# Score products of the windowed attention: PSUM layout, matmul order and contraction depth for the low key part, with the matching bias read and the tensor engine's block loop written out

A Trainium2 kernel in raw Bass, reviewed for correctness before it was run.

## The reference

~~~python
import jax, jax.numpy as jnp
from jax import lax
import numpy as np
D_MODEL = 1024
BATCH = 1
SEQ = 512
DEPTH = 1
D_CONV = D_MODEL
CONV_WIDTH = 3
HEAD_DIM = 64
N_HEADS = D_MODEL // HEAD_DIM
N_KV_HEADS = N_HEADS // 8
GROUP = N_HEADS // N_KV_HEADS
WINDOW = 128
BLOCK = 128
N_BUCKETS = 32
MAX_DISTANCE = 128
D_FF = 4 * D_MODEL
EPS = 1e-6
NEG_INF = -1e30
Q_COLS = N_HEADS * HEAD_DIM
KV_COLS = N_KV_HEADS * HEAD_DIM
IN_COLS = 3 * D_CONV + Q_COLS + 2 * KV_COLS + 2 * D_MODEL
SPLITS = (D_CONV, 2 * D_CONV, 3 * D_CONV,
          3 * D_CONV + Q_COLS,
          3 * D_CONV + Q_COLS + KV_COLS,
          3 * D_CONV + Q_COLS + 2 * KV_COLS,
          3 * D_CONV + Q_COLS + 2 * KV_COLS + D_MODEL)
kernel_name = "hybrid_conv_swa_gated_block"
def rmsnorm(x, g):
    xf = x.astype(jnp.float32)
    y = xf * lax.rsqrt(jnp.mean(xf * xf, axis=-1, keepdims=True) + EPS)
    return (y * g.astype(jnp.float32)).astype(x.dtype)
def t5_causal_bucket(dist):
    n = np.maximum(dist, 0)
    max_exact = N_BUCKETS // 2
    ratio = np.log(np.maximum(n, max_exact).astype(np.float32) / max_exact) / np.log(MAX_DISTANCE / max_exact)
    large = max_exact + (ratio * (N_BUCKETS - max_exact)).astype(np.int32)
    large = np.minimum(large, N_BUCKETS - 1)
    return np.where(n < max_exact, n, large).astype(np.int32)
def short_conv(u, w):
    c = u.shape[-1]
    return lax.conv_general_dilated(
        u, w[:, None, :].astype(u.dtype), window_strides=(1,),
        padding=[(CONV_WIDTH - 1, 0)],
        dimension_numbers=("NWC", "WIO", "NWC"),
        feature_group_count=c)
def sliding_window_attention(q, k, v, sinks, rel_bias):
    b, t = q.shape[0], q.shape[1]
    nb = t // BLOCK
    qb = q.reshape(b, nb, BLOCK, N_KV_HEADS, GROUP, HEAD_DIM)
    pad = ((0, 0), (BLOCK, 0), (0, 0), (0, 0))
    kp = jnp.pad(k, pad).reshape(b, nb + 1, BLOCK, N_KV_HEADS, HEAD_DIM)
    vp = jnp.pad(v, pad).reshape(b, nb + 1, BLOCK, N_KV_HEADS, HEAD_DIM)
    kb = jnp.concatenate([kp[:, :-1], kp[:, 1:]], axis=2)
    vb = jnp.concatenate([vp[:, :-1], vp[:, 1:]], axis=2)
    s = jnp.einsum("bnqkgd,bnskd->bnkgqs", qb, kb).astype(jnp.float32) * (HEAD_DIM ** -0.5)
    qi = np.arange(BLOCK)[:, None]
    kj = np.arange(2 * BLOCK)[None, :]
    dist = qi + BLOCK - kj
    in_window = (dist >= 0) & (dist < WINDOW)
    bias = rel_bias.astype(jnp.float32)[t5_causal_bucket(dist)]
    bias = jnp.transpose(bias, (2, 0, 1)).reshape(N_KV_HEADS, GROUP, BLOCK, 2 * BLOCK)
    key_pos = np.arange(nb)[:, None] * BLOCK + kj - BLOCK
    mask = in_window[None] & (key_pos >= 0)[:, None, :]
    s = jnp.where(mask[:, None, None], s + bias, NEG_INF)
    sink = jnp.broadcast_to(sinks.astype(jnp.float32).reshape(N_KV_HEADS, GROUP, 1, 1),
                            s.shape[:-1] + (1,))
    p = jax.nn.softmax(jnp.concatenate([s, sink], axis=-1), axis=-1)[..., :-1]
    o = jnp.einsum("bnkgqs,bnskd->bnqkgd", p.astype(vb.dtype), vb)
    return o.reshape(b, t, N_HEADS * HEAD_DIM)
def setup_inputs(seed: int = 0) -> dict:
    key = jax.random.key(seed)
    ks = jax.random.split(key, 14)
    f32 = jnp.float32
    nrm = lambda k, shape, scale: jax.random.normal(k, shape, f32) * scale
    return {
        "x": nrm(ks[0], (BATCH, SEQ, D_MODEL), 1.0),
        "attn_norm_g": 1.0 + nrm(ks[1], (DEPTH, D_MODEL), 0.05),
        "w_in": nrm(ks[2], (DEPTH, D_MODEL, IN_COLS), D_MODEL ** -0.5),
        "conv_w": nrm(ks[3], (DEPTH, CONV_WIDTH, D_CONV), CONV_WIDTH ** -0.5),
        "w_conv_out": nrm(ks[4], (DEPTH, D_CONV, D_MODEL), D_CONV ** -0.5),
        "attn_sinks": nrm(ks[5], (DEPTH, N_HEADS), 0.5),
        "rel_bias": nrm(ks[6], (N_BUCKETS, N_HEADS), 0.5),
        "w_attn_out": nrm(ks[7], (DEPTH, Q_COLS, D_MODEL), Q_COLS ** -0.5),
        "w_o": nrm(ks[8], (DEPTH, D_MODEL, D_MODEL), D_MODEL ** -0.5),
        "mlp_norm_g": 1.0 + nrm(ks[9], (DEPTH, D_MODEL), 0.05),
        "w_up": nrm(ks[10], (DEPTH, D_MODEL, D_FF), D_MODEL ** -0.5),
        "w_down": nrm(ks[11], (DEPTH, D_FF, D_MODEL), D_FF ** -0.5),
        "final_norm_g": 1.0 + nrm(ks[12], (D_MODEL,), 0.05),
    }
def reference(x, attn_norm_g, w_in, conv_w, w_conv_out, attn_sinks, rel_bias, w_attn_out, w_o,
              mlp_norm_g, w_up, w_down, final_norm_g):
    b, t, _ = x.shape
    for l in range(DEPTH):
        h = rmsnorm(x, attn_norm_g[l])
        proj = h @ w_in[l]
        u_b, u_c, u_x, q, k, v, g_conv, g_attn = jnp.split(proj, SPLITS, axis=-1)
        y_conv = (u_b * short_conv(u_c * u_x, conv_w[l])) @ w_conv_out[l]
        attn = sliding_window_attention(
            q.reshape(b, t, N_HEADS, HEAD_DIM),
            k.reshape(b, t, N_KV_HEADS, HEAD_DIM),
            v.reshape(b, t, N_KV_HEADS, HEAD_DIM),
            attn_sinks[l], rel_bias)
        y_attn = attn @ w_attn_out[l]
        mixed = jax.nn.sigmoid(g_conv) * y_conv + jax.nn.sigmoid(g_attn) * y_attn
        x = x + mixed @ w_o[l]
        h2 = rmsnorm(x, mlp_norm_g[l])
        x = x + jnp.square(jax.nn.relu(h2 @ w_up[l])) @ w_down[l]
    return rmsnorm(x, final_norm_g)
_drawn_inputs = setup_inputs
def setup_inputs(seed=0):
    import zlib
    import numpy as np
    out = dict(_drawn_inputs(seed))
    spreads = {}
    factors = {'attn_sinks': 8.0}
    for name, (base, spread) in spreads.items():
        noise = np.random.default_rng([zlib.crc32(name.encode()), seed]).standard_normal(out[name].shape)
        drawn = base * np.exp(spread * noise) if base else spread * noise
        out[name] = __import__('jax').numpy.asarray(drawn.astype(out[name].dtype))
    for name, factor in factors.items():
        out[name] = (out[name] * factor).astype(out[name].dtype)
    return out
~~~

## The kernel before

This version passed the check below.

Parts that the change does not touch are left out, as marked.

~~~python
from contextlib import ExitStack
import numpy as np
import concourse.bass as bass
from concourse import mybir
F32 = mybir.dt.float32
F32R = mybir.dt.float32r
ALU = mybir.AluOpType
ACT = mybir.ActivationFunctionType
P = 128
D = 1024
T = 512
KT = D // P
TB = T // P
HEADS, KV, HD = 16, 2, 64
QUADS = 4
WINDOW, BUCKETS, MAX_DIST = 128, 32, 128
FF = 4 * D
EPS, NEG = 1e-6, -1e30
SCALE = HD ** -0.5
COL_B, COL_C, COL_X, COL_Q = 0, D, 2 * D, 3 * D
COL_KV = 4 * D
COL_GC = COL_KV + 2 * KV * HD
COL_GA = COL_GC + D
SC = 256
S_KV = 0
S_MIX = 1
S_OUT = S_MIX + 3 * 4
STAGES = 13
GC, GA, CO, AO, WO = range(5)
M1, N2, M6, M5, M7, M3, N4 = range(7)
MOVING = ("B11", "B21", "T2", "T1", "T3", "B22", "T4")
H_SUMS = {M6: 0, M5: 1, M7: 2, M3: 3}
H_HIGHS = {M7: 0, M6: 1, M5: 2, M3: 3}
LATE_TILES = (0, 4, 1, 5, 2, 6, 3, 7)
KV_ORDER = (0, 1, 4, 5, 2, 6, 3, 7)
# ... lines 36 to 53 left out
KINDS = (["kv"] + ["c", "x", "b"] * 4)
FREES = {"kv": "AD", "c": "AA", "x": "DD", "b": "DD"}
# ... lines 56 to 61 left out
PARTED = [CO, AO] + list(range(WO, STAGES, 2))
# ... lines 63 to 70 left out
PART_SLOTS = (3, 4, 0, 1, 2, 0, 4) + (1, 2, 0, 4, 1, 2, 0) + (4, 1, 2, 0, 1, 2, 0)
# ... lines 72 to 88 left out
def home_of(s, name):
# ... lines 90 to 98 left out
    return {"B11": 0, "B22": 1, "T2": 2}[name] if s < WO else {"B11": 7, "B22": 1, "T2": 8}[name]
def frees(engine, half, t):
    return sum(FREES[KINDS[x]][half] == engine for x in range(t + 1))
class Pass:
# ... lines 103 to 117 left out
def build(nc, x, attn_norm_g, w_in, conv_w, w_conv_out, attn_sinks, rel_bias, w_attn_out, w_o,
          mlp_norm_g, w_up, w_down, final_norm_g, out):
    ctx = ExitStack()
    with ctx:
# ... lines 122 to 170 left out
        BUF = 4 * 2048
# ... lines 172 to 183 left out
        h2_a11, h2_a12, h2_a21, h2_a22 = (place(n, [P, 4, 2 * P], offset=o) for n, o in (
            ("h2_a11", h2_at[M5]), ("h2_a12", h2_at[M3]), ("h2_a21", h2_at[M7]), ("h2_a22", h2_at[N4] + BUF // 2)))
        hs_at = [qa_at + 2 * BUF, qa_at + 3 * BUF, two[3], two_at + 4 * KV * T + 4 * 8 * 2 * P]
        hs_hi = [place(f"hs_hi{i}", [P, 4, 2 * P], F32R, offset=o) for i, o in enumerate(hs_at)]
        hs_lo = [place(f"hs_lo{i}", [P, 4, 2 * P], F32R, offset=o + BUF // 2) for i, o in enumerate(hs_at)]
        hs_sum = [place(f"hs_sum{i}", [P, 4, 2 * P], offset=two[2] + BUF // 2 if i == 1 else o + BUF // 2)
                  for i, o in enumerate(hs_at)]
        hs_part = place("hs_part", [P, 4, 2 * P], offset=hs_at[0])
        pr_at = two_at + 4 * KV * T
        q_at = {M1: ring[4], N2: ring[5], M6: pr_at, M5: one_at + BUF, M7: one[2], M3: ring[1], N4: pr_at}
        ql_at = {**q_at, M1: ring[0], N2: one_at, M6: ring[0]}
# ... lines 195 to 200 left out
        pcol = place("pcol", [P, 5 * KT])
        rbt = place("rbt", [HEADS, BUCKETS])
        rrow_at = top[0]
        prow = place("prow", [5 * KT, P])
        ext = place("ext", [HEADS, 3 * P])
        rrow = place("rrow", [P, T], offset=rrow_at)
        vdif = place("vdif", [P, TB - 1, KV * HD], offset=rrow_at)
        sink = place("sink", [P, HEADS])
        eps = place("eps", [P, 1])
        ssq = place("ssq", [P, TB])
# ... lines 211 to 222 left out
        bias_rows = nc.dram_tensor("bias_rows", (HEADS, 3 * P), F32)
        h_sums = nc.dram_tensor("h_sums", (4, 2, P, 8 * P), F32)
        pair = [ctx.enter_context(nc.psum_tensor(f"pair{i}", [P, 2, T], F32)) for i in range(4)]
        bank = [pair[i // 2][:, i % 2, :] for i in range(8)]
        def region(s, i):
            chain, n2 = ((0, 1), (3, 0), (1, 3), (0, 1))[s] if s < WO else (0, 1) if is_up(s) else (1, 3)
            other = 3 if s == WO else 2
            return {N2: 2 if s == WO else n2, M5: other, M3: other}.get(i, chain)
        B_SC, B_PT, B_PV, B_VT = 2, 4, 6, 3
        B_KV, B_TILE = 2, 2
        Q_REGION = {N2: 0, M5: 2, M3: 2}
        def sem(name):
            return ctx.enter_context(nc.semaphore(name))
# ... lines 236 to 313 left out
        HS = (M7, M6, M5, M3)
        Q_ORDER = (M1, N2, M6, M5, M7, M3, N4)
# ... lines 316 to 336 left out
        def rows_of(b):
            return slice(P * ((b + 2) % TB), P * ((b + 2) % TB) + P)
        CORNERS = ((0, 0), (1, 1), (0, 1), (1, 0))
        def attn_gate(at_):
# ... lines 341 to 352 left out
        def block_values(n, kb):
            t = vnat[:, cols(n, 1), :] if kb else vdif[:, cols(n - 1, 1), :]
            return t.rearrange("p b (g d) -> p (b g) d", g=KV)
        def early(b):
            return 0 if b < 2 else 1
        block = ctx.enter_context(nc.Block())
        @block.sync
        def _(sp):
# ... lines 361 to 402 left out
            sp.wait_ge(q_prod, 8)
            band = bass.AP(bias_rows, 0, [[1, P], [3 * P, HEADS], [1, 2 * P]])
            sp.dma_start(bias[:, :, :], band).then_inc(bias_in, 16)
            sp.wait_ge(q_prod, 12)
# ... lines 407 to 481 left out
        def _(pool):
# ... lines 483 to 488 left out
            pool.wait_ge(x_in[TB - 1], 16)
            with nc.allow_non_contiguous_dma("a table of 32 x 16"):
                pool.dma_start(rbt[:, :], rel_bias.rearrange("b h -> h b")).then_inc(table_in, 16)
            pool.dma_start(sink[:, :], bass.AP(attn_sinks.tensor, 0, [[0, P], [1, HEADS]])).then_inc(table_in, 16)
            def add_q(i, kh, nh, done):
                pool.dma_start(q_raw[i][:, :].rearrange("p (k n) -> p k n", k=4),
# ... lines 495 to 502 left out
            for b in range(BUCKETS):
                dist = np.flatnonzero(bucket == b)
                m0, n = 2 * P - 1 - int(dist[-1]), len(dist)
                g.tensor_copy(ext[:, m0:m0 + n], rbt[:, b:b + 1].to_broadcast([HEADS, n])).then_inc(ext_step, 1)
            for t in (tz[:, :, 0:2],):
                g.memset(t, 0.0).then_inc(zeroed, 1)
# ... lines 509 to 558 left out
            def gain(b):
                pool.wait_ge(ss3_ready, b + 1)
                ch = early(b)
                r = res[:, b, 512 * ch:512 * ch + 512]
                g.tensor_tensor(r, r, gfin[:, 512 * ch:512 * ch + 512], ALU.mult).then_inc(gained, 1)
            pool.wait_ge(gfin_in, 16)
            gain(0)
            gain(1)
        N_ZEROED = 1
        @block.tensor
        def _(pe):
            mm = nc.tensor.matmul
            def transposed_strip(s, step, it, t, tstep, rhs, hooks={}):
                first = first_of(it)
                w = wgt[weight_slot(s + step * first)][:, :, :].rearrange("p c (k n) -> p c k n", k=KT)
                quarters = [(j, e) for j in range(2) for e in range(2)]
                for q, (j, e) in enumerate(quarters):
                    if e == 0 and t + tstep * first > 0:
                        who = FREES[KINDS[t - 1 + tstep * first]][j]
                        wait(pe, (free_act if who == "A" else free_dve)[j],
                             at(lambda v: frees(who, j, v), t - 1, tstep, it))
                    if j == 0:
                        wait(pe, lo_ready, at(lambda v: 2 * v + e + 1, s, step, it))
                    for k in range(4 * e, 4 * e + 4):
                        half = cols(j * P, P)
                        wh, wl = w[:, 0, k, half], w[:, 1, k, half]
                        mm(bank[j][:, :], wh, rhs[:, 0, k, :], start=(k == 0), stop=False)
                        mm(bank[j][:, :], wh, rhs[:, 1, k, :], start=False, stop=False)
                        last = mm(bank[j][:, :], wl, rhs[:, 0, k, :], start=False, stop=(k == KT - 1))
                    if e == 1:
                        last.then_inc(half_ready[j], 1)
                    for f in hooks.get(q, ()):
                        f()
            def scores(n, qd):
                if qd == 0:
                    pe.wait_ge(free_dve[1], 1)
                    wait(pe, qs_ready, 2 * n + 2)
                wait(pe, logits, 4 * n + qd)
                kbs, lo = keys_of(n)
                keys = cols((n + kbs[0] - 1) * P, len(kbs) * P)
                for i in range(4):
                    head = 4 * qd + i
                    acc = bank[B_SC + i // 2][:, 256 * (i % 2) + lo:256 * (i % 2) + 256]
                    q = qs[:, head // 2, head % 2, :]
                    kg = head // (HEADS // KV)
                    mm(acc, q, khi[:, kg, keys], start=True, stop=False)
                    last = mm(acc, q, klo[:, kg, keys], start=False, stop=True)
                last.then_inc(qk_ready, 1)
            def transpose_probs(n, qd):
                wait(pe, p_ready, 4 * n + (qd + 1))
                wait(pe, pt_ready, 4 * n + qd)
                for i in range(4):
                    c = 2 * (i % 2) + i // 2
                    last = nc.tensor.transpose(bank[B_PT][:, c * P:(c + 1) * P], pr[:, qd % 2, i, P:2 * P], ident[:, :])
                last.then_inc(t_ready, 1)
            def values(n, qd):
                wait(pe, pt_ready, 4 * n + (qd + 1))
                if qd == 0:
                    wait(pe, vs_ready, n + 1)
                wait(pe, pv_out, 4 * n + qd)
                kg = qd // 2
                steps = [(kb, part) for kb in reversed(keys_of(n)[0]) for part in range(2)]
                for e, (kb, part) in enumerate(steps):
                    if e == 2:
                        wait(pe, pt_masked, 8 * n + (2 * qd - 6))
                    last = mm(bank[B_PV][:, :], vs[:, kb, kg, :, :].rearrange("p a d -> p (a d)"), pt[:, part, kb, :],
                              start=(e == 0), stop=(e == len(steps) - 1))
                last.then_inc(pv_ready, 1)
            def tile_place(k):
                return bank[B_TILE + k % 4][:, 2 * P * (k // 4):2 * P * (k // 4) + 2 * P]
            def x_transposes(b):
                pe.wait_ge(xn_ready, b + 1)
                for n in range(4):
                    for k in (n, n + 4):
                        last = nc.tensor.transpose(tile_place(k)[:, P * (b % 2):P * (b % 2) + P],
                                                   xn[:, b, k * P:(k + 1) * P], ident[:, :])
                    if b % 2:
                        last.then_inc(xt_ready, 1)
            def idle_transposes(n):
                for _ in range(n):
                    nc.tensor.transpose(bank[KT - 2][:, 3 * P:T], ident[:, :], ident[:, :])
            pe.wait_ge(ident_step, 3)
            idle_transposes(25)
            pe.wait_ge(rows_in, 16 * 3)
            nc.tensor.transpose(bank[KT - 1][:, T - 5 * KT:T], prow[:, :], ident[0:5 * KT, 0:5 * KT]).then_inc(par_t, 1)
            x_transposes(0)
            x_transposes(1)
            idle_transposes(4)
            def q_product(i, between={}):
# ... lines 648 to 651 left out
                else:
                    ahi, alo = (four_of(h[:, part, :, :], *{M1: (0, 0), N2: (0, 1), N4: (1, 1)}[i]) for part in range(2))
                acc = four(Q_REGION.get(i, 3))
                for kind in range(3):
                    w, a_ = ((whi, ahi), (whi, alo), (wlo, ahi))[kind]
# ... lines 657 to 675 left out
                    for k, f in order:
                        if i in (M6, M5) and kind == 0 and (k, f) == (2, 0):
                            pe.wait_ge(q_high, {M6: 8, M5: 10}[i])
                        if early_ and k + 1 > seen:
# ... lines 680 to 685 left out
                            elif k % 2 == 0:
                                pe.wait_ge(q_low, 2 * at_ + k // 2 + 1)
                        last = mm(acc[:, f, :], w[:, k, f * P:(f + 1) * P], a_[:, k, :],
                                  start=(i in (M1, N2, M5) and kind == 0 and k == 0 and f % 2 == 0),
                                  stop=(kind == 2 and k == 3), skip_group_check=True)
                        if kind == 2 and k == 3 and f % 2 == 1:
                            last.then_inc(q_prod, 1)
# ... lines 693 to 698 left out
            def kv_strip():
                w = wgt[weight_slot(S_KV)][:, :, :].rearrange("p c (k n) -> p c k n", k=KT)
                for j in range(2):
                    if j:
                        pe.wait_ge(wide, 4)
                    for at_, k in enumerate(KV_ORDER):
                        if j == 0:
                            pe.wait_ge(lo_ready, k // 4 + 1)
                            pe.wait_ge(h_ready, 8 + max(LATE_TILES.index(k), 1) + 1)
                        half = cols((1 - j) * P, P)
                        wh, wl = w[:, 0, k, half], w[:, 1, k, half]
                        first, end = at_ == 0, at_ == KT - 1
                        acc = bank[B_KV + j][:, :]
                        mm(acc, wh, h[:, 0, k, :], start=first, stop=False)
                        mm(acc, wh, h[:, 1, k, :], start=False, stop=False)
                        last = mm(acc, wl, h[:, 0, k, :], start=False, stop=end)
                    last.then_inc(half_ready[j], 1)
            q_product(M1)
            q_product(N2, {0: late_transposes})
            kv_strip()
            pe.wait_ge(q_c11_base, 1)
            def value_transposes():
                pe.wait_ge(free_act[0], 1)
                pe.wait_ge(free_dve[1], 1)
                for b in range(TB):
                    last = nc.tensor.transpose(bank[B_VT][:, b * P:(b + 1) * P], ty[:, 1, b * P:(b + 1) * P],
                                               ident[:, :])
                last.then_inc(vt_done, 1)
            q_product(M6)
            q_product(M5)
            pe.wait_ge(q_c12_base, 1)
            q_product(M7)
            value_transposes()
            pe.wait_ge(q_c22_base, 1)
            q_product(M3)
            pe.wait_ge(q_c22, 1)
            q_product(N4)
            pe.wait_ge(q_c11, 1)
            def mixer_block(n, it, before):
                def on(f, m, qd):
                    return lambda: f(m, qd)
                prev = before is not None
                transposed_strip(S_MIX, 3, it, S_MIX, 3, h, hooks={
                    1: [on(values, before, 2)] if prev else [],
                    2: [on(scores, n, 0)] + ([on(transpose_probs, before, 3)] if prev else [])})
                transposed_strip(S_MIX + 1, 3, it, S_MIX + 1, 3, h, hooks={
                    0: ([on(values, before, 3)] if prev else []) + [on(scores, n, 1)],
                    2: [on(transpose_probs, n, 0)],
                    3: [on(scores, n, 2)]})
                transposed_strip(S_MIX + 2, 3, it, S_MIX + 2, 3, h, hooks={
                    0: [on(values, n, 0)],
                    1: [on(transpose_probs, n, 1)],
                    2: [on(scores, n, 3)],
                    3: [on(values, n, 1), on(transpose_probs, n, 2)]})
            mixer_block(0, 0, None)
            mixer_block(1, 1, 0)
            with pe.Fori(2, TB) as n:
                mixer_block(n, Pass(n, 2, TB), n - 1)
            def residual_transposes(i, j, r):
                for k in range(4):
                    for b in range(2):
                        last = nc.tensor.transpose(four(r)[:, k, b * P:(b + 1) * P],
                                                   res[:, 2 * i + b, 512 * j + k * P:512 * j + (k + 1) * P], ident[:, :])
                last.then_inc(rt_ready, 1)
            def mixed_transposes(at_, r):
                i, j = CORNERS[at_]
                pe.wait_ge(mix_done, at_ + 1)
                pe.wait_ge(mix_ready, at_) if at_ in (1, 2) else None
                for k in range(4):
                    for b in range(2):
                        c = P * (k % 2)
                        last = nc.tensor.transpose(four(r)[:, k, b * P:(b + 1) * P],
                                                   four_of(mixed, i, j)[:, 2 * b + k // 2, c:c + P], ident[:, :])
                last.then_inc(mix_t, 1)
            def row_transposes():
                pe.wait_ge(rbc_ready, 1)
                pe.wait_ge(h2_raw, 12)
                for b in range(TB):
                    last = nc.tensor.transpose(bank[7][:, b * P:(b + 1) * P], rbc[:, b, :], ident[:, :])
                last.then_inc(rrow_t, 1)
            def weight_parts(s, i):
                n = unit(s, i)
                thi = high[n % 2][:, :].rearrange("p (k n) -> p k n", k=4)
                tlo = home_lo[home_of(s, MOVING[i])][:, :].rearrange("p (k n) -> p k n", k=4)
                return n, thi, tlo
            def up_product(s, i, fresh, between=None):
                n, whi, wlo = weight_parts(s, i)
                acc = four(region(s, i))
                ahi, alo = h2_hi[i], h2_lo[i]
                for kind in range(3):
                    if kind == 0:
                        pe.wait_ge(m_hi, n + 1)
                        if s == WO + 1:
                            pe.wait_ge(h2_split, i + 1)
                    elif kind == 1:
                        if s == WO + 1:
                            pe.wait_ge(h2_ready, i + 1)
                    else:
                        pe.wait_ge(m_lo, n + 1)
                    w, a_ = ((whi, ahi), (whi, alo), (wlo, ahi))[kind]
                    for f in range(4):
                        for k in range(4):
                            last = mm(acc[:, f, :], w[:, k, f * P:(f + 1) * P], a_[:, k, :],
                                      start=(fresh and kind == 0 and k == 0 and f % 2 == 0),
                                      stop=(kind == 2 and k == 3), skip_group_check=True)
                        if kind == 2 and f % 2 == 1:
                            last.then_inc(prod, 1)
                    if between and kind == between[0]:
                        between[1]()
            def product(s, i, fresh, between={}):
# ... lines 809 to 818 left out
                for at_, (b, kind) in enumerate(order):
# ... lines 820 to 838 left out
                    for k in range(4):
                        last = mm(pair[region(s, i)][:, b, :], a_[:, k, b * P:(b + 1) * P], w[:, k, :],
                                  start=(fresh and kind == 0 and k == 0), stop=(kind == 2 and k == 3),
                                  skip_group_check=True)
                    if kind == 2:
                        last.then_inc(prod, 1)
# ... lines 845 to 863 left out
            for s in range(STAGES):
                if is_up(s):
# ... lines 866 to 868 left out
                    else:
                        pe.wait_ge(relu_done, 4 * ((s - WO - 1) // 2))
                    up_product(s, M1, True, between=(1, corner_21) if s == WO + 1 else None)
                    pe.wait_ge(drained, drained_before(s + 1))
                    up_product(s, N2, True)
                    pe.wait_ge(copied, 3 * g + 1)
                    up_product(s, M6, False)
                    if s == WO + 1:
                        pe.wait_ge(h2_raw, 16)
                    up_product(s, M5, True, between=(0, row_transposes) if s == WO + 1 else None)
                    pe.wait_ge(copied, 3 * g + 2)
                    up_product(s, M7, False)
                    pe.wait_ge(copied, 3 * g + 3)
                    up_product(s, M3, False)
                    pe.wait_ge(summed, summed_no(s, 2))
                    up_product(s, N4, False)
                    continue
                if s < WO:
# ... lines 887 to 890 left out
                    elif s == AO:
                        pe.wait_ge(gate_done, 5)
                    product(s, M1, True)
                    if s == GC:
                        pe.wait_ge(logits, QUADS * TB)
                    product(s, N2, s == GC, between={4: last_values_2} if s == GC else {})
                    pe.wait_ge(copied, copied_no(s, 1))
                    product(s, M6, False, between={2: last_values_3} if s == GC else {})
                    if s > GC:
                        pe.wait_ge(summed, summed_no(s - 1, 3))
                    product(s, M5, True)
                    pe.wait_ge(copied, copied_no(s, 2))
                    if s == AO:
                        mixed_transposes(0, 3)
                    product(s, M7, False)
                    pe.wait_ge(copied, copied_no(s, 3))
                    product(s, M3, False)
                    pe.wait_ge(summed, summed_no(s, 2))
                    product(s, N4, False, between={1: mixed_corner_22} if s == AO else {})
                    continue
                base_ = drained_before(s)
                more = 1 if s == STAGES - 1 else 0
                pe.wait_ge(weighed, 1) if s == WO else pe.wait_ge(summed, summed_no(s - 1, 1))
                product(s, M1, True, between={2: mixed_corner_12, 4: mixed_corner_21} if s == WO else {})
                if s == WO:
                    pe.wait_ge(mix_ready, 3)
# ... lines 917 to 919 left out
                pe.wait_ge(drained, base_ + 1) if s > WO else None
                product(s, M6, False)
                if s == WO:
                    pe.wait_ge(mix_ready, 4)
                    pe.wait_ge(drained, 1)
                    residual_transposes(0, 0, 0)
                pe.wait_ge(summed, summed_no(s - 1, 3))
                product(s, M5, True)
                pe.wait_ge(drained, base_ + 2 + more)
                product(s, M7, False)
                pe.wait_ge(drained, base_ + 3 + more)
                product(s, M3, False)
                pe.wait_ge(drained, base_ + 4 + more)
                if s == WO:
                    pe.wait_ge(h2_raw, 4)
                    residual_transposes(1, 1, 0)
                product(s, N4, False, between={2: corner_12} if s == WO else {})
        @block.scalar
        def _(act):
# ... lines 939 to 985 left out
            def tile_of(k):
                return bank[B_TILE + k % 4][:, 2 * P * (k // 4):2 * P * (k // 4) + 2 * P]
            def tile_high(half, at_, k):
                act.wait_ge(xt_ready, 4 * half + k % 4 + 1)
                a(h[:, 0, k, cols(2 * P * half, 2 * P)], tile_of(k), ACT.Copy, scale=pcol[:, g1 + k:g1 + k + 1]
                  ).then_inc(h_hi, 1)
            def tile_whole(at_, k):
# ... lines 993 to 1031 left out
            act.wait_ge(half_ready[0], 1)
            a(ty[:, 1, :], bank[B_KV][:, :], ACT.Copy).then_inc(free_act[0], 1)
            sum_high(M6)
            q_high_t2()
# ... lines 1036 to 1040 left out
            act.wait_ge(half_ready[1], 1)
            for kg in range(KV):
                for up in range(2):
                    a(khi[HD * up:HD * up + HD, kg, :], bank[B_KV + 1][HD * kg:HD * kg + HD, :], ACT.Copy,
                      scale=SCALE).then_inc(k_hi, 1)
            q_copy(1, 1, M5, q_c22_base)
# ... lines 1047 to 1054 left out
            def stage_queries(n):
# ... lines 1056 to 1058 left out
                for par in range(2):
                    half = slice(HD * par, HD * par + HD)
                    a(qs[half, :, par, ::-1], qa[half, :, cols(n * P, P)], ACT.Copy).then_inc(qs_hi, 1)
            def stage_values(n):
                if isinstance(n, int):
# ... lines 1064 to 1074 left out
            def probs_hi(n, qd):
                wait(act, pv_ready, 4 * n + qd)
                wait(act, t_ready, 4 * n + (qd + 1))
                a(pt[:, 0, 1, :], bank[B_PT][:, :], ACT.Copy).then_inc(pt_hi, 1)
            def lo_share(n, qd):
                wait(act, pv_ready, 4 * n + (qd + 1))
                a(pv_low[:, :], bank[B_PV][HD:2 * HD, :], ACT.Copy).then_inc(low_out, 1)
            def high_part(s, i):
                n, name = unit(s, i), MOVING[i]
# ... lines 1084 to 1094 left out
                a(high[n % 2][:, :], home_raw[home_of(s, name)][:, :], ACT.Copy).then_inc(m_hi, 1)
            def mixer_block(n, it, before):
                if before is not None:
                    probs_hi(before, 2)
# ... lines 1099 to 1102 left out
                for j in range(2):
                    act.wait_ge(half_ready[j], at(lambda v: v + 1, S_MIX, 3, it))
                    a(ta[:, j, :], bank[j][:, :], ACT.Copy).then_inc(free_act[j], 1)
                    if j == 0 and before is not None:
                        probs_hi(before, 3)
# ... lines 1108 to 1126 left out
                exponentials(n, 3)
            mixer_block(0, 0, None)
            with act.Fori(1, TB - 1) as n:
                mixer_block(n, Pass(n, 1, TB - 1), n - 1)
            mixer_block(TB - 1, TB - 1, TB - 2)
            def gate(s, at_):
                i, j = CORNERS[at_]
# ... lines 1134 to 1320 left out
            for s in range(WO + 1, STAGES, 2):
# ... lines 1322 to 1345 left out
                if first:
                    act.wait_ge(rrow_t, 1)
                    a(rrow[:, :], bank[7], ACT.Copy).then_inc(rrow_ready, 1)
                    h2_high(M3)
                    h2_high(N4)
# ... lines 1351 to 1408 left out
        def _(dve):
# ... lines 1410 to 1432 left out
            def tile_of(k):
                return bank[B_TILE + k % 4][:, 2 * P * (k // 4):2 * P * (k // 4) + 2 * P]
            def tile_high(k):
                dve.wait_ge(xt_ready, k + 1)
                v.tensor_scalar(h[:, 0, k, 0:2 * P], tile_of(k), pcol[:, g1 + k:g1 + k + 1], None, ALU.mult
                                ).then_inc(h_hi, 1)
            def tile_low(half, at_, k):
                if half:
                    dve.wait_ge(h_hi, 8 + 2 * (at_ // 2) + 2)
                    if at_ < 2:
                        dve.wait_ge(wide, 2)
                else:
                    dve.wait_ge(h_hi, at_ + 1)
                t = cols(2 * P * half, 2 * P)
                v.scalar_tensor_tensor(out=h[:, 1, k, t], in0=tile_of(k), scalar=pcol[:, g1 + k:g1 + k + 1],
                                       in1=f32(h[:, 0, k, t]), op0=ALU.mult, op1=ALU.subtract).then_inc(h_ready, 1)
# ... lines 1449 to 1452 left out
            dve.wait_ge(par_t, 1)
            v.tensor_copy(pcol[:, :], bank[KT - 1][:, T - 5 * KT:T]).then_inc(par_ready, 1)
            scale_x(1)
            dve.wait_ge(par_ready, 1)
# ... lines 1457 to 1517 left out
            h_s1()
            q_low_part(M6)
            sum_low(M5)
            q_add(0, 0, N2, q_c11_base, q_c11, ALU.add)
            q_low_part(M5)
            sum_low(M7)
            q_low_part(M7)
            h_s4()
            for kg in range(KV):
                src = slice(HD * kg, HD * kg + HD)
                dve.wait_ge(k_hi, 2 * kg + 2)
                for up in range(2):
                    i = v.scalar_tensor_tensor(out=klo[HD * up:HD * up + HD, kg, :], in0=bank[B_KV + 1][src, :],
                                               scalar=SCALE, in1=f32(khi[src, kg, :]), op0=ALU.mult,
                                               op1=ALU.subtract)
            i.then_inc(free_dve[1], 1)
            sum_low(M3)
            q_low_part(M3)
            q_add(1, 1, M7, q_c22_base, q_c22, ALU.subtract)
            dve.wait_ge(vt_done, 1)
            v.tensor_copy(vnat[:, :, :], bank[B_VT][:, :].rearrange("p (b n) -> p b n", b=TB)).then_inc(v_ready, 1)
            q_low_part(N4)
            q_add(0, 1, M3, q_c12_base, q_c12, ALU.add)
            lo_chunks(S_MIX)
            def stage_queries(n):
                for par in range(2):
                    half, other = slice(HD * par, HD * par + HD), slice(HD - HD * par, 2 * HD - HD * par)
                    wait(dve, qs_hi, 2 * n + (par + 1))
                    v.tensor_tensor(qs[other, :, par, ::-1], qa[half, :, cols(n * P, P)], f32(qs[half, :, par, ::-1]),
                                    ALU.subtract).then_inc(qs_ready, 1)
            def stage_values(n):
                wait(dve, vs_hi, n + 1)
                for kb in keys_of(n)[0]:
                    i = v.tensor_tensor(vs[:, kb, :, 1, :], block_values(n, kb), f32(vs[:, kb, :, 0, :]), ALU.subtract)
                i.then_inc(vs_ready, 1)
            def add_bias(n, qd):
                wait_apart(dve, qk_ready, 4 * n + (qd + 1))
                _, lo = keys_of(n)
                for i in range(4):
                    head = 4 * qd + i
                    i_ = v.tensor_tensor_reduce(
                        out=pr[:, qd % 2, i, lo:2 * P],
                        in0=bank[B_SC + i // 2][:, 256 * (i % 2) + lo:256 * (i % 2) + 256],
                        in1=bias[:, head, lo:2 * P], scale=1.0, scalar=sink[:, head:head + 1], op0=ALU.add,
                        op1=ALU.max, accum_out=top_m[:, qd % 2, i:i + 1])
                i_.then_inc(logits, 1)
                wait(dve, logits, 4 * n + (qd + 1))
                v.tensor_scalar(neg_m[:, qd % 2, :], top_m[:, qd % 2, :], -1.0, None, ALU.mult)
                i_ = v.tensor_tensor(snk_d[:, qd % 2, :], sink[:, 4 * qd:4 * qd + 4], top_m[:, qd % 2, :], ALU.subtract)
                if lo == 0:
                    own = pr[:, qd % 2, :, P:2 * P]
                    i_ = v.tensor_tensor(own, own, pr[:, qd % 2, :, 0:P], ALU.max)
                i_.then_inc(shift_ready, 1)
            def normalise(n, qd):
                s = qd % 2
                wait(dve, exp_ready, 4 * n + (qd + 1))
                v.tensor_tensor(tot[:, s, :], den[:, s, :], snk_d[:, s, :], ALU.add).then_inc(tot_ready, 1)
                wait(dve, tot_ready, 4 * n + (qd + 1))
                v.reciprocal(rec[:, s, :], tot[:, s, :]).then_inc(rec_ready, 1)
                wait(dve, rec_ready, 4 * n + (qd + 1))
                for i in range(4):
                    w = pr[:, s, i, P:2 * P]
                    i_ = v.tensor_scalar(w, w, rec[:, s, i:i + 1], None, ALU.mult)
                i_.then_inc(p_ready, 1)
            def probs_lo(n, qd):
                wait(dve, pt_hi, 4 * n + (qd + 1))
                v.tensor_tensor(pt[:, 1, 1, :], bank[B_PT][:, :], f32(pt[:, 0, 1, :]), ALU.subtract).then_inc(pt_ready, 1)
            def attention_out(n, qd):
                wait_apart(dve, low_out, 4 * n + (qd + 1))
                for par in range(2):
                    hi, lo = (t[0:HD, 256 * par:256 * par + 256].rearrange("p (a n) -> p a n", a=2)[:, :, ::-1]
                              for t in (bank[B_PV], pv_low))
                    i = v.tensor_tensor(qa[HD * par:HD * par + HD, 2 * qd:2 * qd + 2, cols(n * P, P)], hi, lo, ALU.add)
                i.then_inc(pv_out, 1)
            def conv(n, it, j):
                dve.wait_ge(half_ready[j], at(lambda w: w + 1, S_MIX + 1, 3, it))
                dve.wait_ge(free_act[j], at(lambda w: frees("A", j, w), S_MIX, 3, it))
                v.tensor_tensor(tz[:, j, 2:T + 2], bank[j][:, :], ta[:, j, :], ALU.mult).then_inc(free_dve[j], 1)
                dve.wait_ge(free_dve[j], at(lambda w: frees("D", j, w), S_MIX + 1, 3, it))
                def tap(i):
                    return pcol[:, cols(n * 2 + (j + (2 + i) * KT), 1)]
                v.tensor_scalar(ty[:, j, :], tz[:, j, 2:T + 2], tap(2), None, ALU.mult).then_inc(conv1, 1)
                for i in (1, 0):
                    dve.wait_ge(conv1, n * 6 + (3 * j + 2 - i))
                    v.scalar_tensor_tensor(out=ty[:, j, :], in0=tz[:, j, i:T + i], scalar=tap(i), in1=ty[:, j, :],
                                           op0=ALU.mult, op1=ALU.add).then_inc(conv1, 1)
            def conv_gate(n, it, j):
                dve.wait_ge(half_ready[j], at(lambda w: w + 1, S_MIX + 2, 3, it))
                wait(dve, conv1, n * 6 + (3 * j + 3))
                v.tensor_tensor(y[:, cols(n * 2 + j, 1), :], bank[j][:, :].rearrange("p (a n) -> p a n", a=1),
                                ty[:, j:j + 1, :], ALU.mult).then_inc(free_dve[j], 1)
            def sum_t2(s):
# ... lines 1610 to 1632 left out
            def low_part(s, i):
                n, home = unit(s, i), home_of(s, MOVING[i])
                dve.wait_ge(m_hi, n + 1)
                v.tensor_tensor(home_lo[home][:, :], home_raw[home][:, :], f32(high[n % 2][:, :]),
                                ALU.subtract).then_inc(m_lo, 1)
            def mixer_block(n, it, before):
                first = before is None
                if not first:
# ... lines 1641 to 1678 left out
            dve.wait_ge(zeroed, N_ZEROED)
            mixer_block(0, 0, None)
            with dve.Fori(1, TB - 1) as n:
                mixer_block(n, Pass(n, 1, TB - 1), n - 1)
            mixer_block(TB - 1, TB - 1, TB - 2)
            def s_low(s, i):
                slot = slot_of(s, i)
# ... lines 1686 to 2024 left out
INPUTS = ["x", "attn_norm_g", "w_in", "conv_w", "w_conv_out", "attn_sinks", "rel_bias", "w_attn_out", "w_o",
          "mlp_norm_g", "w_up", "w_down", "final_norm_g"]
def kernel(**inputs):
# ... lines 2028 to 2031 left out
    for name in INPUTS:
        v = np.ascontiguousarray(inputs[name])
        arrays[f"in_{name}"] = v
        t = nc.dram_tensor(f"in_{name}", v.shape, mybir.dt.from_np(v.dtype), kind="ExternalInput").ap()
        drop = name in ("x", "w_in", "w_conv_out", "w_attn_out", "w_o", "w_up", "w_down")
        args.append(t.rearrange("a b c -> (a b) c") if drop else t)
    result = nc.dram_tensor("out_0", (1, T, D), F32, kind="ExternalOutput").ap()
# ... lines 2039 to 2042 left out
~~~

## The change

The low key part only needs the high part of the query, so its matmul can contract over 64 partitions instead of 128. Even heads then use the lower half of the array and odd heads the upper half, and neighbouring matmuls can overlap. To allow this, the heads of a quad alternate between the two score banks, all four high products are issued before the four low ones, and the bias step on the vector engine reads the new places. The tensor engine's last two mixer blocks are written out with plain integers instead of a hardware loop.

~~~diff
--- before.py
+++ after.py
@@ -597,13 +597,18 @@
                 kbs, lo = keys_of(n)
                 keys = cols((n + kbs[0] - 1) * P, len(kbs) * P)
                 for i in range(4):
                     head = 4 * qd + i
-                    acc = bank[B_SC + i // 2][:, 256 * (i % 2) + lo:256 * (i % 2) + 256]
+                    acc = bank[B_SC + i % 2][:, 256 * (i // 2) + lo:256 * (i // 2) + 256]
                     q = qs[:, head // 2, head % 2, :]
                     kg = head // (HEADS // KV)
-                    mm(acc, q, khi[:, kg, keys], start=True, stop=False)
-                    last = mm(acc, q, klo[:, kg, keys], start=False, stop=True)
+                    mm(acc, q, khi[:, kg, keys], start=(i < 2), stop=False, skip_group_check=True)
+                for i in range(4):
+                    head = 4 * qd + i
+                    acc = bank[B_SC + i % 2][:, 256 * (i // 2) + lo:256 * (i // 2) + 256]
+                    half = slice(HD * (i % 2), HD * (i % 2) + HD)
+                    last = mm(acc, qs[half, head // 2, head % 2, :], klo[half, head // (HEADS // KV), keys],
+                              start=False, stop=True, skip_group_check=True)
                 last.then_inc(qk_ready, 1)
             def transpose_probs(n, qd):
                 wait(pe, p_ready, 4 * n + (qd + 1))
                 wait(pe, pt_ready, 4 * n + qd)
@@ -751,10 +756,10 @@
                     2: [on(scores, n, 3)],
                     3: [on(values, n, 1), on(transpose_probs, n, 2)]})
             mixer_block(0, 0, None)
             mixer_block(1, 1, 0)
-            with pe.Fori(2, TB) as n:
-                mixer_block(n, Pass(n, 2, TB), n - 1)
+            for n in range(2, TB):
+                mixer_block(n, n, n - 1)
             def residual_transposes(i, j, r):
                 for k in range(4):
                     for b in range(2):
                         last = nc.tensor.transpose(four(r)[:, k, b * P:(b + 1) * P],
@@ -1556,9 +1561,9 @@
                 for i in range(4):
                     head = 4 * qd + i
                     i_ = v.tensor_tensor_reduce(
                         out=pr[:, qd % 2, i, lo:2 * P],
-                        in0=bank[B_SC + i // 2][:, 256 * (i % 2) + lo:256 * (i % 2) + 256],
+                        in0=bank[B_SC + i % 2][:, 256 * (i // 2) + lo:256 * (i // 2) + 256],
                         in1=bias[:, head, lo:2 * P], scale=1.0, scalar=sink[:, head:head + 1], op0=ALU.add,
                         op1=ALU.max, accum_out=top_m[:, qd % 2, i:i + 1])
                 i_.then_inc(logits, 1)
                 wait(dve, logits, 4 * n + (qd + 1))
~~~

## The check

The check is the build for the chip, then a run in the instruction-level simulator with its race detector on. The run must end, and the outputs must be finite and agree with the reference within bounds. The ways it can end:

A. it passes
B. a data race: two accesses to the same memory (SBUF, PSUM or DRAM) that nothing orders, a PSUM bank conflict among them
C. a semaphore race: a wait that different increments can meet, or an increment or clear that is not ordered with a wait and can change what the wait sees
D. deadlock or hang: instructions wait on each other for ever, whether the build finds the cycle, the simulator stops, or the run times out
E. NaN or inf turns up in an output or on the way
F. wrong values: finite, but they differ from the reference by more than the check allows
G. a read of memory that was never written or still holds another tile's data, or an access out of bounds
H. the build refuses the kernel: no space, an operand or instruction that the hardware rules do not allow, or a check of the builder such as low-precision accumulation
I. the chip stops the program with an error

## The review, before the run

**Written bits in banks 2 and 3 (`B_SC = 2`).** The high products run i = 0..3 with `start=(i < 2)`.
- Head 0 starts bank 2 at column `lo`, and head 1 starts bank 3.
- Heads 2 and 3 write columns `256+lo..512` of the same banks without a start.
- The Trainium skill's PSUM page says a start clears the bits of the whole 2 KiB bank, and a later write without start overwrites where a bit is clear. Heads 2 and 3 therefore overwrite old data.
- No later start comes before the low products, so those accumulate on all four regions.
- `up_product` already uses this idiom with `f % 2 == 0` and `skip_group_check=True`.
- For n = 0, `lo` is 128 and the same reasoning holds on half the columns.

**Row tiles into one bank.** The low products have K = 64, at partitions 0 or 64.
- The PSUM page forbids different row tiles from writing one bank at the same time.
- Row 0 carries i = 0 and 2, both in bank 2. Row 64 carries i = 1 and 3, both in bank 3. Concurrent tiles never share a bank.
- The preceding K = 128 products use both row halves, so they share rows with every low product and do not run as separate tiles.

**Completion.** Only the last matmul (i = 3) increments `qk_ready`, while i = 2 may overlap it on the other rows. The skill's TensorE page states that matmuls complete in program order, so one increment on the last is enough. The count stays one per (n, qd), matching `wait_apart(dve, qk_ready, 4 * n + (qd + 1))`.

**Operands.** `stage_queries` on the scalar engine writes the high part to `qs[half, :, par, ::-1]` with `half` at `HD * par`.
- `head = 4 * qd + i`, so `head % 2 == i % 2`, and `half = slice(HD * (i % 2), ...)` selects the high part.
- `klo` is written to both halves by `for up in range(2)`, so `klo[half, kg, keys]` holds the same keys at either base.
- Both operands start at the same partition, with shapes [64, 128] and [64, 256] (or [64, 128] when n = 0).

**Numerics.** The only dropped term is low query times low key, which is second order in the split. The high product still contracts both query parts against `khi`.

**Reader.** `add_bias` reads `bank[B_SC + i % 2][:, 256 * (i // 2) + lo:...]`, the same map as the writer. `pr`, `bias` and `top_m` remain indexed by head.

**Reuse of the banks.** `wait(pe, logits, 4 * n + qd)` still precedes the first matmul, and `logits` rises after the fourth read of the previous quad.
- Bank 3 is now written second instead of third, but every wait stands before the whole group.
- The last users of bank 3 before the scores, the key strip and the value transposes, are closed by `free_dve[1]` and by `qs_ready`. The latter follows the `vnat` copy on the vector engine.
- `pe.wait_ge(logits, QUADS * TB)` still guards N2 of `GC` in the same pair.

**Loop written out.** n = 2 and 3 with `it = n` take the integer path that `mixer_block(1, 1, 0)` already uses.
- For n = 3, `KINDS[t - 1 + tstep * first]` reaches at most 3 - 1 + 9 = 11 of 13 entries.
- The old loop resolved `weight_slot(s + step * first)` once for both trips, so slots for s + 6 and s + 9 must agree. The integer form uses the same slots.
- `on` binds its arguments and the hooks run at once, so no closure sees a later n.
- Wait values are the same expressions in n. Increments per block are unchanged, so no new cycle of waits appears.

**Least trust.** The least certain place is the K = 64 low matmul at base partition 64. `khi` and `klo` are read back through `f32(...)`, which points to float32r operands, and no other matmul shown uses a half-height tile of that type. Partition 64 is a legal row position, M = 128 needs no column tile, and nothing shown forbids the form.

Chances: A 83%, B 4%, C 1%, D 2%, E 1%, F 3%, G 1%, H 4%, I 1%.

Forecast: A

## The result

The version passed the check. It also gave the right result on a Trainium2 chip.

## An earlier try

An earlier version of this change failed with a data race:

~~~text
PsumBankConflict: PSUM bank conflict (core 0): PE WRITE(pair1) and the earlier PE WRITE(pair1) both use PSUM bank 3, partitions 0-31, and nothing orders them: the earlier instruction is PE instruction #492 and engine PE is only synchronized with PE instructions through #450. PSUM collision: two Tensor Engine matmuls from different row tiles (stationary operands at SBUF partitions 64 and 0, tiling mode 64x128) write the same PSUM bank quadrant (partitions 0-127 and 0-127) without ordering. The PE array runs different row tiles of one tiling mode concurrently; on trn2 this is NRT error 1004 (PSUM_COLLISION) at 4 or more fp32 columns per matmul and silently wrong sums at 1-2 columns. Order the two with a semaphore wait, or put them on different banks. (neuron-cc's scheduler fences such pairs, in a pass concourse does not run; Tile serializes the accesses to each PSUM bank.)
Prior Instruction I-1183 :  PE Matmult out=[dt.float32@pair1_set+896:[[1024, 128], [1, 128]]] in=[dt.float32r@klo_68_set+65536:[[1024, 64], [1, 128]], dt.float32r@qs_61_set+131456:[[2048, 64], [1, 128]]] start_tensor_calc=False stop_tensor_calc=True tile_size=(64, 128) tile_position=(64, 0) 
[cut]
~~~

From that version to this one:

~~~diff
--- before.py
+++ after.py
@@ -592,25 +592,25 @@
             def scores(n, qd):
                 if qd == 0:
                     pe.wait_ge(free_dve[1], 1)
                     wait(pe, qs_ready, 2 * n + 2)
                 wait(pe, logits, 4 * n + qd)
                 kbs, lo = keys_of(n)
                 keys = cols((n + kbs[0] - 1) * P, len(kbs) * P)
                 for i in range(4):
                     head = 4 * qd + i
-                    acc = bank[B_SC + i // 2][:, 256 * (i % 2) + lo:256 * (i % 2) + 256]
+                    acc = bank[B_SC + i % 2][:, 256 * (i // 2) + lo:256 * (i // 2) + 256]
                     q = qs[:, head // 2, head % 2, :]
                     kg = head // (HEADS // KV)
-                    mm(acc, q, khi[:, kg, keys], start=(i % 2 == 0), stop=False, skip_group_check=True)
-                for i in (0, 3, 2, 1):
+                    mm(acc, q, khi[:, kg, keys], start=(i < 2), stop=False, skip_group_check=True)
+                for i in range(4):
                     head = 4 * qd + i
-                    acc = bank[B_SC + i // 2][:, 256 * (i % 2) + lo:256 * (i % 2) + 256]
+                    acc = bank[B_SC + i % 2][:, 256 * (i // 2) + lo:256 * (i // 2) + 256]
                     half = slice(HD * (i % 2), HD * (i % 2) + HD)
                     last = mm(acc, qs[half, head // 2, head % 2, :], klo[half, head // (HEADS // KV), keys],
                               start=False, stop=True, skip_group_check=True)
                 last.then_inc(qk_ready, 1)
             def transpose_probs(n, qd):
                 wait(pe, p_ready, 4 * n + (qd + 1))
                 wait(pe, pt_ready, 4 * n + qd)
                 for i in range(4):
                     c = 2 * (i % 2) + i // 2
@@ -1556,19 +1556,19 @@
                     i = v.tensor_tensor(vs[:, kb, :, 1, :], block_values(n, kb), f32(vs[:, kb, :, 0, :]), ALU.subtract)
                 i.then_inc(vs_ready, 1)
             def add_bias(n, qd):
                 wait_apart(dve, qk_ready, 4 * n + (qd + 1))
                 _, lo = keys_of(n)
                 for i in range(4):
                     head = 4 * qd + i
                     i_ = v.tensor_tensor_reduce(
                         out=pr[:, qd % 2, i, lo:2 * P],
-                        in0=bank[B_SC + i // 2][:, 256 * (i % 2) + lo:256 * (i % 2) + 256],
+                        in0=bank[B_SC + i % 2][:, 256 * (i // 2) + lo:256 * (i // 2) + 256],
                         in1=bias[:, head, lo:2 * P], scale=1.0, scalar=sink[:, head:head + 1], op0=ALU.add,
                         op1=ALU.max, accum_out=top_m[:, qd % 2, i:i + 1])
                 i_.then_inc(logits, 1)
                 wait(dve, logits, 4 * n + (qd + 1))
                 v.tensor_scalar(neg_m[:, qd % 2, :], top_m[:, qd % 2, :], -1.0, None, ALU.mult)
                 i_ = v.tensor_tensor(snk_d[:, qd % 2, :], sink[:, 4 * qd:4 * qd + 4], top_m[:, qd % 2, :], ALU.subtract)
                 if lo == 0:
                     own = pr[:, qd % 2, :, P:2 * P]
                     i_ = v.tensor_tensor(own, own, pr[:, qd % 2, :, 0:P], ALU.max)
~~~

## Which parts matter

Each of these was run through the same check:

- the change without its part at lines 601 to 605 (from `acc = bank[B_SC + i // 2][:, 256 * (i % 2) + lo:256 * (i % 2) + 256]`) of the kernel before: gave wrong values ("output 0 (1, 512, 1024): relative error 6.410e-02 (under 2e-2 is asked for); farthest at (0, 27, 907): -0.5223144292831421 for -1.031877040863037")
- the change without its part at lines 755 to 756 (from `with pe.Fori(2, TB) as n:`) of the kernel before: was refused by the build ("AssertionError: matmul with a register-addressed operand needs every operand at partition 0; lhsT starts at partition 64 /   line 746, in mixer_block: transposed_strip(S_MIX, 3, it, S_MIX, 3, h, hooks={ /   line 591, in transposed_strip: f()")
- the change without its part at lines 1560 to 1560 (from `in0=bank[B_SC + i // 2][:, 256 * (i % 2) + lo:256 * (i % 2) + 256],`) of the kernel before: gave wrong values ("output 0 (1, 512, 1024): relative error 6.410e-02 (under 2e-2 is asked for); farthest at (0, 27, 907): -0.5223145484924316 for -1.031877040863037")

## Why

**Row tiles and banks.** This is the riskiest place, and the earlier try decides it. The low products contract over 64 partitions with `half = slice(HD * (i % 2), HD * (i % 2) + HD)`, so even heads sit at row 0 and odd heads at row 64. The tool states that the array runs different row tiles of one tiling mode concurrently, and that two of them must not write one bank quadrant unordered.

In the earlier try the bank was `B_SC + i // 2` and the low order was `(0, 3, 2, 1)`. The reported earlier write is at `pair1` offset 896 = 512 + 256 + 128. That is bank 3, second half, with `lo` = 128, so i = 3, at `tile_position=(64, 0)`. The other party has its stationary operand at partition 0 and also writes bank 3. Only i = 2 fits, and it comes next in that order.

The new map `bank[B_SC + i % 2]` ties bank to row: i = 0, 2 are row 0 in bank 2, and i = 1, 3 are row 64 in bank 3. No two different row tiles share a bank in any order of the four.

**Reader and writer.** `add_bias` must follow the new map. Leaving out either side alone (601 to 605, or 1560) gave relative error 6.410e-02. In both cases i = 1 and i = 2 of each quad read each other's scores while bias and sink stay by head. The first of these runs uses the old full-depth low product and the second the half-depth one. Their farthest values, -0.5223144292831421 and -0.5223145484924316, differ by about 1.2e-7. That fits the dropped low-query by low-key term being tiny, though it is one element of two wrong outputs.

**Starts.** All four high products now come before any low one, so two groups are open in each bank. `start=(i < 2)` clears each bank's written bits once. Heads 2 and 3 find clear bits and overwrite, and the low products then accumulate.
- `start=True` on every head would let i = 2 clear the bits of i = 0, whose low product would then replace its high product (not run).
- The earlier try's `start=(i % 2 == 0)` under the new map would start bank 2 twice and bank 3 never (not run).

**The loop.** `for n in range(2, TB)` is not cosmetic. With `pe.Fori(2, TB)` kept, the build refused: "matmul with a register-addressed operand needs every operand at partition 0; lhsT starts at partition 64". In the loop `keys` depends on a register n, and odd heads start at partition 64. With integers the address is static and the form is accepted.

**Order against the vector engine.** `wait(pe, logits, 4 * n + qd)` stands before the first product of a quad, and `last.then_inc(qk_ready, 1)` stays one increment per quad on the last-issued matmul. The race detector accepted it.

**Not settled.** No run separates the new start flags from the new layout, since both lie in the part at 601 to 605. No run tries another low order under the new map, or takes the wrong half of `qs`. Nothing shown measures whether the low products overlap or whether the kernel is faster.

## On a chip

The Trainium skill's PSUM page says that the chip does not guard the written bits, so a wrong start gives wrong numbers with no error, and that row tiles colliding on a bank raise error 1004 or silently spoil sums. A simulator pass leaves open whether its models of both match the chip; here the version also gave the right result on a Trainium2 chip. That result says nothing about speed or actual overlap.

## The review in hindsight

The forecast was right. The deciding step was "Concurrent tiles never share a bank", worked out head by head from `i % 2`; the earlier try failed on exactly that rule. The count of written bits and the match of `add_bias` with the writer also hold, and the runs with one side left out confirm the second.

There is one real gap. The review treated the written-out loop as a harmless rewrite and checked that the integer form agrees with the old path (table index, weight slots, closures, wait values). It did not ask why the loop had to go. This build refuses the partition-64 operand together with the register-addressed `keys` in one matmul, so the loop change is a condition of the half-height products as written. The review did name the matmul at partition 64 as its least certain place, but tied the doubt to dtype and tile form instead of to addressing.

A smaller slip: it says `khi` and `klo` are both read back through `f32(...)`, while the printed lines show this for `khi` only. The tool message confirms float32r for `klo`.

## What to carry to other kernels

When a matmul is cut to part of the contraction rows, list row tile, tiling mode and PSUM bank for every matmul of the group, and among matmuls of one tiling mode let each bank quadrant be written from one row tile only or order the writes. When groups that used to close one after another are left open together in a bank, recount the starts: one per bank and 32-partition quadrant, on the first matmul issued there, and check that the groups use disjoint columns. Change the readers of a moved PSUM layout in the same step, and check whether a matmul with an operand at a partition other than 0 still has a register-addressed operand, as inside a hardware loop, because this build refuses that.
